# A change to a kernel

A Trainium2 kernel in Tile for eight cores. Each change is traced through the code before it is run; then its result is given, and at the end why.

## The inputs

From the reference program:

~~~python
D_MODEL = 1024
BATCH = 1
SEQ = 1024
DEPTH = 2
ATTN_HEADS = 8
ATTN_HEAD_DIM = 64
ATTN_WIDTH = ATTN_HEADS * ATTN_HEAD_DIM
HGRN_HEADS = 4
HGRN_HEAD_DIM = 128
HGRN_WIDTH = HGRN_HEADS * HGRN_HEAD_DIM
MIX_WIDTH = ATTN_WIDTH + HGRN_WIDTH
IN_PROJ_WIDTH = 3 * ATTN_WIDTH + 4 * HGRN_WIDTH
DILATED_PATTERNS = ((128, 1), (512, 4), (2048, 16))
ROPE_THETA = 10000.0
HGRN_CHUNK = 16
MLP_HIDDEN = 4 * D_MODEL
NORM_EPS = 1e-6
MASK_VALUE = -1e30
kernel_name = 'hymba_hgrn2_dilated_swa_hybrid'
_drawn_inputs = setup_float32
def setup_float32(seed: int = 0) -> dict:
    key = jax.random.key(0)
    ks = jax.random.split(key, 12)
    f32 = jnp.float32
    x = jax.random.normal(ks[0], (BATCH, SEQ, D_MODEL), f32)
    norm_mix = 1.0 + 0.02 * jax.random.normal(ks[1], (DEPTH, D_MODEL), f32)
    w_in = jax.random.normal(ks[2], (DEPTH, D_MODEL, IN_PROJ_WIDTH), f32) * D_MODEL ** -0.5
    attn_out_gain = 1.0 + 0.02 * jax.random.normal(ks[3], (DEPTH, ATTN_WIDTH), f32)
    hgrn_lb_logits = 0.1 * jax.random.normal(ks[4], (DEPTH, HGRN_WIDTH), f32)
    hgrn_out_gain = 1.0 + 0.02 * jax.random.normal(ks[5], (DEPTH, HGRN_HEAD_DIM), f32)
    w_out = jax.random.normal(ks[6], (DEPTH, MIX_WIDTH, D_MODEL), f32) * MIX_WIDTH ** -0.5
    norm_mlp = 1.0 + 0.02 * jax.random.normal(ks[7], (DEPTH, D_MODEL), f32)
    w_up = jax.random.normal(ks[8], (DEPTH, D_MODEL, MLP_HIDDEN), f32) * D_MODEL ** -0.5
    w_down = jax.random.normal(ks[9], (DEPTH, MLP_HIDDEN, D_MODEL), f32) * MLP_HIDDEN ** -0.5
    norm_final = 1.0 + 0.02 * jax.random.normal(ks[10], (D_MODEL,), f32)
    return {'x': x, 'norm_mix': norm_mix, 'w_in': w_in, 'attn_out_gain': attn_out_gain,
            'hgrn_lb_logits': hgrn_lb_logits, 'hgrn_out_gain': hgrn_out_gain,
            'w_out': w_out, 'norm_mlp': norm_mlp, 'w_up': w_up, 'w_down': w_down,
            'norm_final': norm_final}
def setup_float32(seed=0):
    import zlib
    import numpy as np
    out = dict(_drawn_inputs(seed))
    spreads = {}
    factors = {'attn_out_gain': 40.347,
     'hgrn_lb_logits': 29.254,
     'hgrn_out_gain': 66.977,
     'norm_mlp': 9.142,
     'norm_final': 25.133}
    for name, (base, spread) in spreads.items():
        noise = np.random.default_rng([zlib.crc32(name.encode()), seed]).standard_normal(out[name].shape)
        drawn = base * np.exp(spread * noise) if base else spread * noise
        out[name] = __import__('jax').numpy.asarray(drawn.astype(out[name].dtype))
    for name, factor in factors.items():
        out[name] = (out[name] * factor).astype(out[name].dtype)
    return out
def setup_inputs():
    return {k: jnp.asarray(v).astype(jnp.bfloat16) for k, v in setup_float32(0).items()}
~~~

## The kernel

This version passes the check below. Parts that the changes do not touch are left out, as marked.

~~~python
import math
import ml_dtypes
import numpy as np
from concourse import bass, mybir
F32 = mybir.dt.float32
BF16 = mybir.dt.bfloat16
ACTF = mybir.ActivationFunctionType
ALU = mybir.AluOpType
AX = mybir.AxisListType
EPS = 1e-6
NEG = -1e30
GROUPS = [list(range(8))]
LEVELS = (64, 32, 16, 8)
DIAG = 8
FLOOR = math.exp(10.0)
DEPTH = 6
BIAS = {('norm', 0): 11500.0, ('mlp', 1): 5500.0, ('attp', 0): 22200.0, ('norm', 1): 2200.0, ('out', 1): 11500.0, ('qkv', 0): 8000.0, ('out', 0): 6000.0, ('fgate', 1): 8600.0, ('attp', 1): 25000.0, ('mlp', 0): 2000.0, ('state', 0): 6000.0, ('state', 1): 2000.0, ('att', 1): 7300.0, ('fgate', 0): 2000.0, ('qkv', 1): 24200.0, ('pairs', 1): 5400.0, ('att', 0): 2000.0, ('qgate', 1): 12800.0, ('ogate', 0): 700.0, ('ogate', 1): 4500.0, ('pairs', 0): -1500.0}
FILL = 1024
HT = (4096 - FILL) // 8
def input_shard_spec():
    return {"x": (None, ("core_a", "core_b", "hbm"), None)}
def _bf(a):
    return np.asarray(a, dtype=np.float32).astype(ml_dtypes.bfloat16)
def _log_count_split():
    best = None
    for mant in range(128):
        d = float(np.float32(1.0 + mant / 128.0))
        a = float(_bf(math.log(2) / d))
        b = float(_bf(math.log(3) / d))
        err = max(abs(a * d - math.log(2)), abs(b * d - math.log(3)))
        if best is None or err < best[0]:
            best = (err, d, a, b)
    return best[1:]
def _tables():
    d, a2, a3 = _log_count_split()
    val = {0: NEG, 1: 0.0, 2: a2, 3: a3}
    def count(dist):
        c = 0
        if 0 <= dist <= 128:
            c += 1
        if 0 <= dist <= 512 and dist % 4 == 0:
            c += 1
        if 0 <= dist <= 2048 and dist % 16 == 0:
            c += 1
        return c
    by_dist = np.array([val[count(x)] for x in range(-128, 1024)], dtype=np.float32)
    p = np.arange(128)[:, None]
    f = np.arange(128)[None, :]
    mq = np.concatenate([by_dist[128 + 128 * b + p - f] for b in range(7, -1, -1)], axis=1)
    mk = np.concatenate([by_dist[128 + 128 * b + f - p] for b in range(7, -1, -1)], axis=1)
    ident = np.eye(128, dtype=np.float32)
    lv = []
    for h in LEVELS:
        lv.append(((p // (2 * h) == f // (2 * h)) & ((p // h) % 2 == 0) & ((f // h) % 2 == 1)).astype(np.float32))
    lv.append(((p // DIAG == f // DIAG) & (p <= f)).astype(np.float32))
    mq = np.where(mq == np.float32(a2), np.float32(math.log(2)), np.where(mq == np.float32(a3), np.float32(math.log(3)), mq))
    consts = _bf(np.concatenate([ident, ident * d, mq, mk] + lv, axis=1))
    pos = np.arange(1024, dtype=np.float32)
    inv = (np.float32(10000.0) ** (-np.arange(32, dtype=np.float32) / np.float32(32))).astype(np.float32)
# ... lines 60 to 65 left out
class Buf:
    def __init__(self, tag=None, t=None):
        self.tag, self.t, self.acc, self.left, self.slot, self.end = tag, t, [], 0, None, 0.0
    def __getitem__(self, k):
        return self.t[k]
class Op:
    __slots__ = ("eng", "cost", "fn", "deps", "succ", "bufs", "prio", "end", "npend", "bias", "alt")
LAT = {"PE": 190, "ACT": 160, "DVE": 140, "POOL": 150, "CC": 100, "DMA": 2000}
class Plan:
    def __init__(self):
        self.ops, self.tags, self.grp, self.layer, self.filler = [], {}, None, 0, None
    def tag(self, name, n, make):
        self.tags[name] = {"free": [(0.0, i) for i in range(n)], "make": make}
    def op(self, eng, cost, fn, r=(), w=(), alt=None):
        o = Op()
        o.eng, o.cost, o.fn, o.deps, o.succ, o.bufs, o.end = eng, cost, fn, set(), [], set(), None
        for items, wr in ((r, False), (w, True)):
            for it in items:
                b, key = it if isinstance(it, tuple) else (it, None)
                for k2, o2, w2 in b.acc:
                    if (wr or w2) and (key is None or k2 is None or key == k2) and o2 is not o:
                        o.deps.add(o2)
                o.bufs.add(b)
        for items, wr in ((r, False), (w, True)):
            for it in items:
                b, key = it if isinstance(it, tuple) else (it, None)
                b.acc.append((key, o, wr))
        for b in o.bufs:
            b.left += 1
        o.bias, o.alt = BIAS.get((self.grp, self.layer), 0.0), alt
        self.ops.append(o)
        return o
    @staticmethod
    def lat(a, b):
        if a.eng == b.eng:
            return 0 if a.eng in ("PE", "DMA", "POOL") else 60
        return LAT["CC" if a.eng == "POOL" and a.cost > 1200 else a.eng]
    def run(self):
        for o in self.ops:
            for d in o.deps:
                d.succ.append(o)
            o.npend = len(o.deps)
        for o in reversed(self.ops):
            o.prio = o.cost + max([s.prio + self.lat(o, s) for s in o.succ], default=0.0)
        free = {}
        ready = {}
        cand = [o for o in self.ops if not o.npend]
        for o in cand:
            ready[o] = 0.0
        n = 0
        while cand:
            best, opts = {}, []
            for o in cand:
                t0 = ready[o]
                for b in o.bufs:
                    if b.tag is not None and b.slot is None:
                        fl = self.tags[b.tag]["free"]
                        if not fl:
                            break
                        t0 = max(t0, fl[0][0] + 150)
                else:
                    t, use = max(free.get(o.eng, 0.0), t0), (o.eng, o.cost, o.fn)
                    if o.alt is not None:
                        t2 = max(free.get(o.alt[0], 0.0), t0)
                        if t2 + o.alt[1] < t + o.cost:
                            t, use = t2, o.alt
                    opts.append((t, o, use))
                    best[use[0]] = min(t, best.get(use[0], 1e18))
            assert best, "no slot"
            eng = min(best, key=best.get)
            lim = best[eng] + (40 if eng != "DMA" else 0)
            t, o, use = max((c for c in opts if c[2][0] == eng and c[0] <= lim), key=lambda c: c[1].prio + c[1].bias)
            o.eng, o.cost, o.fn = use
            if eng == "PE" and self.filler is not None:
                n_ = int((t - free.get("PE", 400.0) - 150) / 136)
                if n_ > 1:
                    self.filler(n_)
            for b in o.bufs:
                if b.tag is not None and b.slot is None:
                    tg = self.tags[b.tag]
                    _, b.slot = tg["free"].pop(0)
                    b.t = tg["make"](b.slot)
            o.end = t + o.cost
            free[eng] = o.end
            o.fn()
            n += 1
            for b in o.bufs:
                b.left -= 1
                b.end = max(b.end, o.end)
                if b.left == 0 and b.tag is not None:
                    fl = self.tags[b.tag]["free"]
                    fl.append((b.end, b.slot))
                    fl.sort()
            cand.remove(o)
            for s in o.succ:
                s.npend -= 1
                ready[s] = max(ready.get(s, 0.0), o.end + self.lat(o, s))
                if not s.npend:
                    cand.append(s)
        assert n == len(self.ops)
        return max(o.end for o in self.ops)
def cp(cols, n=1):
    return n * max(30.0, 0.53 * cols)
def ca(n, sb=False, acc=False):
    return 52 + 0.833 * n + (42 if sb else 0) + (92 if acc else 0)
def cd(n, rate=1.04):
    return 70 + rate * n
def kernel(tc, ins, outs):
    nc = tc.nc
    V, S, G, T = nc.vector, nc.scalar, nc.gpsimd, nc.tensor
    consts_np, rope_np = _tables()
    nconst = consts_np.shape[1]
    consts_d = nc.inline_tensor(consts_np, name="k_consts")
    rope_d = nc.inline_tensor(rope_np, name="k_rope")
    pid = nc.sync.partition_id()
    P = Plan()
    op = P.op
    x_in = ins["x"]
    w_in, w_out, w_up, w_down = ins["w_in"], ins["w_out"], ins["w_up"], ins["w_down"]
    with (
        tc.sbuf_pool(name="cst", bufs=1) as cst,
        tc.sbuf_pool(name="wk", bufs=1) as wk,
        tc.psum_pool(name="ps", bufs=1) as ps,
    ):
        def sbuf_tag(tag, n, shape, dt):
            P.tag(tag, n, lambda i: wk.tile(list(shape), dt, name=tag, tag="%s_%d" % (tag, i)))
        P.tag("ps", 7, lambda i: ps.tile([128, 512], F32, name="bank", tag="bank%d" % i))
        sbuf_tag("w", 9, [128, 4096], BF16)
        sbuf_tag("xb", 4, [128, 8, 512], BF16)
        sbuf_tag("gain", 2, [128, 1024], BF16)
        sbuf_tag("xr", 3, [128, 1024], F32)
        sbuf_tag("f512", 9, [128, 512], F32)
        sbuf_tag("b512", 18, [128, 512], BF16)
        sbuf_tag("b1k", 8, [128, 1024], BF16)
# ... lines 200 to 203 left out
        def PS():
            return Buf("ps")
        def bf(b):
            return b[:].bitcast(BF16)
        def hs(i):
            return slice(i * 512, (i + 1) * 512)
        warm = ps.tile([128, 512], F32, name="warm", tag="warm")
        def keep_warm(n):
            for _ in range(n):
                T.matmul(warm[:, 0:256], lhsT=zt[:, 0:128], rhs=zt[:, 0:256], start=True, stop=True)
        P.filler = keep_warm
        S.preload_act_table_set("natural_log_exp_and_others")
        x0 = cst.tile([128, 1024], BF16, name="x0")
        nc.sync.dma_start(out=x0[:], in_=x_in[0])
        gsrc = [ins["norm_mix"][0], ins["norm_mlp"][0], ins["norm_mix"][1], ins["norm_mlp"][1], ins["norm_final"][:]]
        con = cst.tile([128, nconst], BF16, name="con")
        ident = con[:, 0:128]
        identd = con[:, 128:256]
        mq = con[:, 256:1280]
        mk = con[:, 1280:2304]
        lvm = con[:, 2304:nconst].rearrange("p (l f) -> p l f", f=128)
        rope = cst.tile([128, 256], BF16, name="rope")
        wdmas = []
        def wdma(out, in_):
            d = nc.sync.dma_start(out=out, in_=in_)
            if len(wdmas) >= DEPTH:
                tc.add_manual_dep(d.ins, wdmas[-DEPTH].ins.name, mybir.DependencyInfo(
                    mybir.DependencyClass.Sync, mybir.DependencyReason.DATA), reason="few weight loads in flight")
            wdmas.append(d)
        Q = Buf()
        def wchunk(src_ap, a, n):
            b = Buf("w")
            def go():
                v = b[:][:, 0:a * n].rearrange("p (a b) -> p a b", a=a)
                for i in range(a):
                    for c in range(0, n, 512):
                        e = min(n, c + 512)
                        wdma(v[:, i, c:e], src_ap[:, i, c:e])
            op("DMA", a * n * 256 / 330, go, w=[b, Q])
            b.view = lambda: b[:][:, 0:a * n].rearrange("p (a b) -> p a b", a=a)
            return b
        def load_in(l, c):
            return wchunk(w_in[l][:, c * 512:(c + 1) * 512].rearrange("(k p) n -> p k n", p=128), 8, 512)
        def load_out(l, c):
            return wchunk(w_out[l][c * 512:(c + 1) * 512, :].rearrange("(k p) n -> p k n", p=128), 4, 1024)
        def load_up(l, c):
            return wchunk(w_up[l][:, c * 512:(c + 1) * 512].rearrange("(k p) n -> p k n", p=128), 8, 512)
        def load_down(l, c):
            return wchunk(w_down[l][c * 512:(c + 1) * 512, :].rearrange("(k p) n -> p k n", p=128), 4, 1024)
        def load_up_tp(l):
            return wchunk(w_up[l][:, bass.ds(pid * HT + FILL, HT)].rearrange("(k p) n -> p k n", p=128), 8, HT)
        def load_down_tp(l):
            return wchunk(w_down[l][bass.ds(pid * HT + FILL, HT), :].rearrange("(k p) n -> p k n", p=128), HT // 128, 1024)
        def load_gain(i):
            b = Buf("gain")
            op("DMA", 800, lambda: nc.sync.dma_start(out=b[:], in_=gsrc[i].unsqueeze(0).to_broadcast([128, 1024])), w=[b, Q])
            return b
        g0 = wk.tile([128, 1024], BF16, name="gain0", tag="gain0")
        nc.scalar.dma_start(out=g0[:], in_=gsrc[0].unsqueeze(0).to_broadcast([128, 1024]))
        nc.scalar.dma_start(out=con[:, 0:256], in_=consts_d[:, 0:256])
        rows16 = cst.tile([16, 128], BF16, name="rows16")
        hgain = cst.tile([128, 2, 128], BF16, name="hgain")
        scn = cst.tile([128, 512], F32, name="scn")
        rv = cst.tile([128, 8, 65], BF16, name="rv")
        rqk = cst.tile([65, 2, 8, 128], BF16, name="rqk")
        one_c = cst.tile([128, 1], F32, name="one_c")
        eps_c = cst.tile([128, 1], F32, name="eps_c")
        zt = cst.tile([128, 512], BF16, name="zt")
        sts = cst.tile([128, 8, 64], F32, name="sts")
        cols = cst.tile([128, 16], F32, name="cols")
        lbs = cst.tile([128, 12], F32, name="lbs")
# ... lines 275 to 284 left out
        B_x0 = Buf(None, x0)
        op("DMA", 1500, lambda: None, w=[B_x0, gain[0], Q])
        for c in (0, 1, 2):
            W[0, c] = load_in(0, c)
            if c == 1:
                op("DMA", 200, lambda: nc.sync.dma_start(out=rope[:], in_=rope_d[bass.ds(pid * 128, 128), :]), w=[B_rope, Q])
        for c in (4, 3):
            W[0, c] = load_in(0, c)
        op("DMA", 1700, lambda: nc.sync.dma_start(out=con[:, 256:nconst], in_=consts_d[:, 256:nconst]), w=[B_mask, Q])
        def small():
            nc.sync.dma_start(out=rows16[0:8, :], in_=ins["hgrn_lb_logits"][:, :].rearrange("l (h p) -> (l h) p", p=128))
            nc.sync.dma_start(out=rows16[8:16, :], in_=ins["attn_out_gain"][:, :].rearrange("l (h p) -> (l h) p", p=128))
            for l in range(2):
                nc.sync.dma_start(out=hgain[:, l, :], in_=ins["hgrn_out_gain"][l].unsqueeze(0).to_broadcast([128, 128]))
        B_r16 = Buf()
        op("DMA", 400, small, w=[B_r16, B_hg, Q])
        for c in (5, 6):
            W[0, c] = load_in(0, c)
        gain[1] = load_gain(1)
        b = PS()
        op("PE", 60, lambda b=b: T.transpose(bf(b)[:, 0:16], rows16[:], ident[0:16, 0:16]), r=[B_r16], w=[b])
        sc = Buf("s")
        sc2 = Buf("s")
        def lb1(b=b):
            V.tensor_copy(out=cols[:], in_=bf(b)[:, 0:16])
            V.tensor_tensor(out=sc[:, 0:4], in0=cols[:, 0:4], in1=cols[:, 4:8], op=ALU.max)
            for i in range(2):
                V.tensor_tensor(out=sc2[:, 4 * i:4 * i + 4], in0=cols[:, 4 * i:4 * i + 4], in1=sc[:, 0:4], op=ALU.subtract)
        op("DVE", 400, lb1, r=[b], w=[sc, sc2, B_lbs])
        op("ACT", 70, lambda: S.activation(sc2[:], sc2[:], ACTF.Exp), w=[sc2])
        def lb2():
            V.tensor_tensor(out=sc[:, 4:8], in0=sc2[:, 0:4], in1=sc2[:, 4:8], op=ALU.add)
            V.reciprocal(out=sc[:, 4:8], in_=sc[:, 4:8])
            V.tensor_tensor(out=lbs[:, 0:4], in0=sc2[:, 4:8], in1=sc[:, 4:8], op=ALU.mult)
            V.tensor_scalar(out=lbs[:, 4:8], in0=lbs[:, 0:4], scalar1=-1.0, scalar2=1.0, op0=ALU.mult, op1=ALU.add)
            V.tensor_scalar(out=lbs[:, 8:12], in0=lbs[:, 4:8], scalar1=-1.0, scalar2=None, op0=ALU.mult)
        op("DVE", 500, lb2, r=[sc2, sc], w=[B_lbs])
        def copy2(n, out, in_, dve, r, w, act=None):
            op("ACT", act or ca(n), lambda: S.copy(out(), in_()), r=r, w=w,
               alt=("DVE", dve, lambda: V.tensor_copy(out=out(), in_=in_())))
        def scale2(n, out, in_, sc, act, dve, r, w):
            op("ACT", act, lambda: S.activation(out(), in_(), ACTF.Copy, scale=sc()), r=r, w=w,
               alt=("DVE", dve, lambda: V.tensor_scalar(out=out(), in0=in_(), scalar1=sc(), scalar2=None, op0=ALU.mult)))
        def mul2(out, a, b, r, w):
            op("DVE", 335, lambda: V.tensor_tensor(out=out(), in0=a(), in1=b(), op=ALU.mult), r=r, w=w,
               alt=("POOL", 1000, lambda: G.tensor_tensor(out=out(), in0=a(), in1=b(), op=ALU.mult)))
        def gained(x, g, f32):
            xg, sq, ss = Buf("b1k"), Buf("b1k"), Buf("s")
            for i in range(2):
                op("DVE", cd(512, 1.04 if f32 else 0.52), lambda i=i: V.tensor_tensor(
                    out=xg[:, hs(i)], in0=x[:, hs(i)], in1=g[:, hs(i)], op=ALU.mult), r=[(x, i), g], w=[(xg, i)])
                op("ACT", ca(512, True, True), lambda i=i: S.activation(
                    sq[:, hs(i)], x[:, hs(i)], ACTF.Square, scale=1.0 / 32.0, accum_out=ss[:, i:i + 1]),
                   r=[(x, i)], w=[(sq, i), (ss, i)])
            return xg, ss
        def inv_rms(ss, power=-0.5):
            rs = Buf("s")
            op("DVE", 70, lambda: V.scalar_tensor_tensor(out=rs[:, 0:1], in0=ss[:, 0:1], scalar=EPS, in1=ss[:, 1:2],
                                                         op0=ALU.add, op1=ALU.add), r=[ss], w=[rs])
            def f():
                S.activation(rs[:, 1:2], rs[:, 0:1], ACTF.Ln)
                S.activation(rs[:, 2:3], rs[:, 1:2], ACTF.Exp, scale=power)
            op("ACT", 250, f, w=[rs])
            return rs
        def transposed(src):
            p, dst = PS(), Buf("b1k")
            for i in range(2):
                def f(i=i):
                    for kt in range(4 * i, 4 * i + 4):
                        T.transpose(bf(p)[:, kt * 128:(kt + 1) * 128], src[:, kt * 128:(kt + 1) * 128], ident)
                op("PE", cp(128, 4), f, r=[(src, i)], w=[(p, i)])
                copy2(512, lambda i=i: dst[:, hs(i)], lambda i=i: bf(p)[:, hs(i)], 331, [(p, i)], [(dst, i)])
            return dst
        def kt_view(hT):
            return hT[:].rearrange("p (a b) -> p a b", a=8)
        def proj_rows(hT, w):
            p = PS()
            for k in range(4):
                def f(k=k):
                    for kt in (2 * k, 2 * k + 1):
                        T.matmul(p[:], lhsT=kt_view(hT)[:, kt, :], rhs=w.view()[:, kt, :], start=kt == 0, stop=kt == 7)
                op("PE", cp(512, 2), f, r=[(hT, k // 2), w], w=[p])
            return p
        def proj_cols(hT, w):
            p = PS()
            for t in range(4):
                def f(t=t):
                    for kt in range(8):
                        T.matmul(p[:, t * 128:(t + 1) * 128], lhsT=w.view()[:, kt, t * 128:(t + 1) * 128],
                                 rhs=kt_view(hT)[:, kt, :], start=kt == 0, stop=kt == 7)
                op("PE", cp(128, 8), f, r=[hT, w], w=[(p, t)])
            return p
        def sigmoid_parts(p, top=float(2.0 ** 60)):
            e, sp, s = Buf("f512"), Buf("f512"), Buf("f512")
            op("ACT", ca(512), lambda: S.activation(e[:], p[:], ACTF.Exp, scale=-1.0), r=[p], w=[e])
            op("DVE", 335, lambda: V.tensor_scalar(out=e[:], in0=e[:], scalar1=top, scalar2=None, op0=ALU.min), w=[e])
            op("ACT", 613, lambda: S.activation(sp[:], e[:], ACTF.Ln, bias=one_c[:]), r=[e], w=[sp])
            op("ACT", 520, lambda: S.activation(s[:], sp[:], ACTF.Exp, scale=-1.0), r=[sp], w=[s])
            return sp, s
        def heads_T(src):
            p, dst = PS(), Buf("b512")
            def f():
                for hd in range(4):
                    T.transpose(bf(p)[:, hd * 128:(hd + 1) * 128], src[:, hd * 128:(hd + 1) * 128], ident)
            op("PE", cp(128, 4), f, r=[src], w=[p])
            copy2(512, lambda: dst[:], lambda: bf(p)[:, 0:512], 331, [p], [dst])
            return dst
        def exchange(cost, pairs, r, w):
            def f():
                ps_ = pairs()
                with tc.collective(replica_groups=GROUPS, shared_outs=[q[0] for q in ps_], sems=1) as cc:
                    (recv,) = cc.sems
                    n = 0
                    for dst, src, pat, sizes in ps_:
                        n += cc.remote_dma_broadcast_einops(dst, src, remote_sem=recv, rearrange=pat, **sizes)
                    cc.wait_inc(recv, n, acquire=[q[0] for q in ps_])
            op("POOL", cost, f, r=r, w=w)
        A2A = "R p S f -> S p R f"
        def h8(b):
            return b[:].rearrange("p (h d) -> p h d", h=8)
        def h4(b):
            return b[:].rearrange("p (h t) -> p h t", h=4)
# ... lines 407 to 410 left out
                op("DVE", 1116, lambda: V.tensor_tensor_scan(out=g[:], data0=scn[:], data1=sp[:], initial=0.0, op0=ALU.mult,
                                                             op1=ALU.subtract), r=[sp], w=[g])
                op("DVE", 335, lambda: V.tensor_scalar(out=kk[:], in0=sg[:], scalar1=-1.0, scalar2=1.0, op0=ALU.mult, op1=ALU.add),
                   r=[sg], w=[kk])
            else:
                lf = Buf("f512")
                def fl():
                    for hd in range(4):
                        sl = slice(hd * 128, (hd + 1) * 128)
                        S.activation(lf[:, sl], sg[:, sl], ACTF.Ln, scale=lbs[:, 4 + hd:5 + hd], bias=lbs[:, hd:hd + 1])
                op("ACT", 4 * 250, fl, r=[sg, B_lbs], w=[lf])
                op("DVE", 1116, lambda: V.tensor_tensor_scan(out=g[:], data0=scn[:], data1=lf[:], initial=0.0, op0=ALU.mult,
                                                             op1=ALU.add), r=[lf], w=[g])
                def fk():
                    for hd in range(4):
                        sl = slice(hd * 128, (hd + 1) * 128)
                        V.tensor_scalar(out=kk[:, sl], in0=sg[:, sl], scalar1=lbs[:, 8 + hd:9 + hd],
                                        scalar2=lbs[:, 4 + hd:5 + hd], op0=ALU.mult, op1=ALU.add)
# ... lines 429 to 431 left out
            def gh():
                return h4(g)
            E, ko, sdec, su, ru, rdec = (Buf("b512"), Buf("b512"), Buf("dec"), Buf("b512"), Buf("b512"), Buf("dec"))
            def fe():
                for hd in range(4):
                    S.activation(h4(E)[:, hd, :], gh()[:, hd, :], ACTF.Exp, scale=-1.0, bias=gh()[:, hd, 127:128])
            op("ACT", 1172, fe, r=[g], w=[E])
            op("DVE", 335, lambda: V.tensor_tensor(out=ko[:], in0=kk[:], in1=E[:], op=ALU.mult), r=[kk, E], w=[ko])
# ... lines 440 to 443 left out
            def fu():
                for hd in range(4):
                    sl = slice(hd * 128, (hd + 1) * 128)
                    T.matmul(pu[:, sl], lhsT=koT[:, sl], rhs=hv[:, sl], start=True, stop=True)
# ... lines 448 to 451 left out
            def scan():
                V.tensor_copy(out=sts[:, 1, :], in_=h8(ru)[:, 0, :])
                for c in range(1, 7):
                    V.scalar_tensor_tensor(out=sts[:, c + 1, :], in0=sts[:, c, :], scalar=rdec[:, c, :], in1=h8(ru)[:, c, :],
                                           op0=ALU.mult, op1=ALU.add)
# ... lines 457 to 466 left out
                def blk(b, nb=nb):
                    return b[:].rearrange("p (n b) -> p n b", n=nb)
                D, E, tt = Buf("f512"), Buf("b512"), Buf("b512")
                def dd(eng, D=D, blk=blk, H=H, nb=nb):
                    eng.tensor_tensor(out=blk(D), in0=blk(g), in1=blk(g)[:, :, H - 1:H].to_broadcast([128, nb, 2 * H]),
                                      op=ALU.subtract)
                op("POOL", 993, lambda dd=dd: dd(G), r=[g], w=[D], alt=("DVE", 602, lambda dd=dd: dd(V)))
                def ex(D=D, E=E, blk=blk, H=H):
                    S.activation(blk(E)[:, :, 0:H], blk(D)[:, :, 0:H], ACTF.Exp, scale=-1.0)
                    S.activation(blk(E)[:, :, H:2 * H], blk(D)[:, :, H:2 * H], ACTF.Exp)
                op("ACT", 614, ex, r=[D], w=[E])
                def mu(E=E, tt=tt, blk=blk, H=H):
                    V.tensor_tensor(out=blk(tt)[:, :, 0:H], in0=blk(kk)[:, :, 0:H], in1=blk(E)[:, :, 0:H], op=ALU.mult)
                    V.tensor_tensor(out=blk(tt)[:, :, H:2 * H], in0=blk(qq)[:, :, H:2 * H], in1=blk(E)[:, :, H:2 * H], op=ALU.mult)
                op("DVE", 410, mu, r=[E, kk, qq], w=[tt])
                if H >= 16:
                    def sub(tt=tt, H=H):
                        for hd in range(4):
                            for b0 in range(0, 128, 2 * H):
                                o = hd * 128 + b0
                                T.matmul(pa[b0:b0 + H, o + H:o + 2 * H], lhsT=tt[:, o:o + H], rhs=tt[:, o + H:o + 2 * H],
                                         start=False, stop=False)
# ... lines 489 to 494 left out
            def blk(b):
                return b[:].rearrange("p (n b) -> p n b", n=nb)
            D, E1, E2, kd_, qd_ = Buf("f512"), Buf("b512"), Buf("b512"), Buf("b512"), Buf("b512")
            def dd(eng):
                eng.tensor_tensor(out=blk(D), in0=blk(g), in1=blk(g)[:, :, DIAG // 2 - 1:DIAG // 2].to_broadcast([128, nb, DIAG]),
                                  op=ALU.subtract)
# ... lines 501 to 507 left out
        def pair_mm(a, b, li):
            p, pm = PS(), Buf("b512")
            def f():
                for hd in range(4):
                    sl = slice(hd * 128, (hd + 1) * 128)
                    T.matmul(p[:, sl], lhsT=a[:, sl], rhs=b[:, sl], start=True, stop=True)
            op("PE", cp(128, 4), f, r=[a, b], w=[p])
            op("DVE", 602, lambda: V.tensor_tensor(out=h4(pm), in0=h4(p), in1=lvm[:, li, :].unsqueeze(1).to_broadcast([128, 4, 128]),
                                                   op=ALU.mult), r=[p, B_mask], w=[pm])
            return pm
        def hgrn_out(l, pms, hv, qi, rst, gg):
            po = PS()
            def f():
                for hd in range(4):
                    sl = slice(hd * 128, (hd + 1) * 128)
                    for li, pm in enumerate(pms):
                        T.matmul(po[:, sl], lhsT=pm[:, sl], rhs=hv[:, sl], start=li == 0, stop=False)
                    T.matmul(po[:, sl], lhsT=qi[:, sl], rhs=rst[:, sl], start=False, stop=True)
            op("PE", cp(128, 16), f, r=pms + [hv, qi, rst], w=[po])
            ss4, sq, pog, rec = Buf("s"), Buf("b512"), Buf("b512"), Buf("b512")
            def fs(lo, hi):
                for hd in range(lo, hi):
                    sl = slice(hd * 128, (hd + 1) * 128)
                    S.activation(sq[:, sl], po[:, sl], ACTF.Square, accum_out=ss4[:, hd:hd + 1])
            op("ACT", 1004, lambda: fs(0, 4), r=[po], w=[sq, ss4])
            op("DVE", 602, lambda: V.tensor_tensor(out=pog[:], in0=po[:], in1=gg[:], op=ALU.mult), r=[po, gg], w=[pog])
            def fl():
                S.activation(ss4[:, 0:4], ss4[:, 0:4], ACTF.Ln, scale=1.0 / 128.0, bias=eps_c[:])
                S.activation(ss4[:, 0:4], ss4[:, 0:4], ACTF.Exp, scale=-0.5)
            op("ACT", 430, fl, w=[ss4])
            def fr():
                for hd in range(4):
                    sl = slice(hd * 128, (hd + 1) * 128)
                    V.tensor_scalar(out=rec[:, sl], in0=pog[:, sl], scalar1=ss4[:, hd:hd + 1], scalar2=None, op0=ALU.mult)
            op("DVE", 420, fr, r=[ss4, pog], w=[rec])
            return heads_T(rec)
        def attention(so):
            for i in range(7, -1, -1):
# ... lines 546 to 549 left out
                for k0, k1 in ch:
                    w_ = (k1 - k0) * 128
                    p, mj, m2 = PS(), Buf("b512"), Buf("sb" if k1 == nk else "s")
                    op("PE", cp(w_), lambda p=p, k0=k0, k1=k1, w_=w_, i=i: T.matmul(
                        p[:, 0:w_], lhsT=rqk[0:64, 0, i, :], rhs=rqk[0:64, 1, k0:k1, :].rearrange("p a b -> p (a b)"),
                        start=True, stop=True), r=[(B_rqk, "d")], w=[p])
                    op("DVE", cd(w_), lambda p=p, mj=mj, m2=m2, m_=m_, k0=k0, k1=k1, w_=w_, i=i: V.tensor_tensor_reduce(
                        out=mj[:, 0:w_], in0=p[:, 0:w_], in1=mq[:, (7 - i + k0) * 128:(7 - i + k1) * 128], scale=1.0,
                        scalar=NEG if m_ is None else m_[:, 0:1], op0=ALU.add, op1=ALU.max, accum_out=m2[:, 0:1]),
                       r=[p, B_mask] + ([m_] if m_ else []), w=[mj, m2])
                    m_ = m2
                P.grp = "attp"
                p = PS()
                op("PE", 70, lambda p=p, m_=m_: T.transpose(bf(p)[64:65, 0:128], m_[:, 0:1], ident), r=[m_], w=[p])
                copy2(128, lambda i=i: rqk[64:65, 0, i, :], lambda p=p: bf(p)[64:65, 0:128], 131, [p], [(B_rqk, i)])
                pT = Buf("b1k")
                for k0, k1 in ch:
                    w_ = (k1 - k0) * 128
                    st = PS()
                    def f(st=st, k0=k0, k1=k1, w_=w_, i=i):
                        T.matmul(st[:, 0:w_], lhsT=identd, rhs=mk[:, (7 - i + k0) * 128:(7 - i + k1) * 128], start=True, stop=False)
                        for kb in range(k0, k1):
                            T.matmul(st[:, (kb - k0) * 128:(kb - k0 + 1) * 128], lhsT=rqk[0:65, 1, kb, :],
                                     rhs=rqk[0:65, 0, i, :], start=False, stop=kb == k1 - 1)
                    op("PE", cp(2 * w_), f, r=[(B_rqk, "d"), (B_rqk, i), B_mask], w=[st])
                    op("ACT", ca(w_), lambda st=st, pT=pT, k0=k0, k1=k1, w_=w_: S.activation(
                        pT[:, k0 * 128:k1 * 128], st[:, 0:w_], ACTF.Exp), r=[st], w=[(pT, k0)])
                pv, rl = PS(), Buf("s")
                def fv(pv=pv, pT=pT, i=i):
                    for kb in range(i + 1):
                        T.matmul(pv[:, 0:65], lhsT=pT[:, kb * 128:(kb + 1) * 128], rhs=rv[:, kb, :], start=kb == 0, stop=kb == i)
                op("PE", cp(80, nk), fv, r=[pT, B_rv], w=[pv])
                op("DVE", 75, lambda pv=pv, rl=rl: V.reciprocal(out=rl[:, 0:1], in_=pv[:, 64:65]), r=[pv], w=[rl])
                scale2(64, lambda i=i: h8(so)[:, i, :], lambda pv=pv: pv[:, 0:64], lambda rl=rl: rl[:, 0:1], 198, 192,
                       [pv, rl], [(so, i)])
        def rope_half(p, rs, i, qk):
            raw, t1, t2 = Buf("b512"), Buf("b512"), Buf("b512")
            scale2(512, lambda: raw[:], lambda: p[:], lambda: rs[:, 2:3], 571, 602, [p, rs], [raw])
            cs = rope[:, i * 128:i * 128 + 64].unsqueeze(1).to_broadcast([128, 8, 64])
            sn = rope[:, i * 128 + 64:i * 128 + 128].unsqueeze(1).to_broadcast([128, 8, 64])
            op("DVE", 335, lambda: V.tensor_tensor(out=h8(t1), in0=h8(raw), in1=cs, op=ALU.mult), r=[raw, B_rope], w=[t1])
            def f():
                V.tensor_tensor(out=h8(t2)[:, :, 0:32], in0=h8(raw)[:, :, 32:64], in1=sn[:, :, 0:32], op=ALU.mult)
                V.tensor_tensor(out=h8(t2)[:, :, 32:64], in0=h8(raw)[:, :, 0:32], in1=sn[:, :, 32:64], op=ALU.mult)
            op("DVE", 404, f, r=[raw, B_rope], w=[t2])
            op("DVE", 335, lambda: V.tensor_tensor(out=qk[:].rearrange("p (h a d) -> p h a d", h=8, a=2)[:, :, i, :],
                                                   in0=h8(t1), in1=h8(t2), op=ALU.add), r=[t1, t2], w=[(qk, "w%d" % i)])
        def mixers(l, x):
            P.layer, P.grp = l, "norm"
            xg, ss = gained(x, gain[2 * l], l == 1)
            hTu = transposed(xg)
            rs = inv_rms(ss)
            qk, sv = Buf("b1k"), Buf("b512")
            P.grp = "qkv"
            pq_ = proj_rows(hTu, W[l, 0])
            pk_ = proj_rows(hTu, W[l, 1])
            pv_ = proj_rows(hTu, W[l, 2])
            rope_half(pq_, rs, 0, qk)
            rope_half(pk_, rs, 1, qk)
            scale2(512, lambda: sv[:], lambda: pv_[:], lambda: rs[:, 2:3], 571, 602, [pv_, rs], [sv])
            sqk, pt = Buf("b1k"), PS()
            for i in range(2):
                def f(i=i):
                    for hd in range(4 * i, 4 * i + 4):
                        T.transpose(bf(pt)[:, hd * 128:(hd + 1) * 128], qk[:, hd * 128:(hd + 1) * 128], ident)
                op("PE", cp(128, 4), f, r=[qk], w=[(pt, i)])
            for i in range(2):
                copy2(512, lambda i=i: sqk[:, hs(i)], lambda i=i: bf(pt)[:, hs(i)], 331, [(pt, i)], [(sqk, i)])
            exchange(3500, lambda: [(rv[:, :, 0:64], h8(sv), A2A, {}),
                                    (rqk[0:64, :, :, :], sqk[:].rearrange("p (h s) -> p h s", h=8),
# ... lines 620 to 623 left out
            for i in range(2):
                op("DVE", 263, lambda i=i: V.tensor_scalar(out=h[:, hs(i)], in0=xg[:, hs(i)], scalar1=rs[:, 2:3], scalar2=None,
                                                           op0=ALU.mult), r=[(xg, i), rs], w=[(h, i)])
            hT = transposed(h)
            pf = proj_cols(hT, W[l, 4])
# ... lines 629 to 638 left out
            op("DVE", 602, lambda: V.scalar_tensor_tensor(out=qq[:], in0=pq[:], scalar=float(128 ** -0.5), in1=sq_[:],
                                                          op0=ALU.mult, op1=ALU.mult), r=[pq, sq_], w=[qq])
            P.grp = "ogate"
            pg = proj_rows(hT, W[l, 6])
            _, sgg = sigmoid_parts(pg)
            gg = Buf("b512")
            op("DVE", 602, lambda: V.tensor_tensor(out=gg[:], in0=pg[:], in1=sgg[:], op=ALU.mult), r=[pg, sgg], w=[gg])
            mul2(lambda: h4(gg), lambda: h4(gg), lambda: hgain[:, l, :].unsqueeze(1).to_broadcast([128, 4, 128]), [B_hg], [gg])
            P.grp = "pairs"
# ... lines 648 to 657 left out
            exchange(1800, lambda: [(h8(ra), h8(so), A2A, {})], [so], [ra])
            xh = Buf("xr")
            for nh in range(2):
                p = PS()
                def f(nh=nh, p=p):
                    for kt in range(4):
                        T.matmul(p[:], lhsT=recT[:, kt * 128:(kt + 1) * 128], rhs=W[l, "oh"].view()[:, kt, hs(nh)],
                                 start=kt == 0, stop=kt == 3)
                op("PE", cp(512, 4), f, r=[recT, W[l, "oh"]], w=[p])
                op("DVE", 602, lambda nh=nh, p=p: V.tensor_tensor(out=xh[:, hs(nh)], in0=p[:], in1=x[:, hs(nh)], op=ALU.add),
                   r=[p, (x, nh)], w=[(xh, nh)])
            sq, rsa = Buf("b512"), Buf("s")
            def fr():
                S.activation(sq[:], ra[:], ACTF.Square, scale=1.0 / math.sqrt(512), accum_out=rsa[:, 0:1])
                S.activation(rsa[:, 1:2], rsa[:, 0:1], ACTF.Ln, bias=eps_c[:])
                S.activation(rsa[:, 2:3], rsa[:, 1:2], ACTF.Exp, scale=-0.5)
            op("ACT", 900, fr, r=[ra], w=[sq, rsa])
            p, aT = PS(), Buf("b512")
            def ft(p=p):
                for kt in range(4):
                    T.transpose(bf(p)[:, kt * 128:(kt + 1) * 128], ra[:, kt * 128:(kt + 1) * 128], ident)
            op("PE", cp(128, 4), ft, r=[ra], w=[p])
            op("DVE", 602, lambda p=p: V.tensor_tensor(
                out=h4(aT), in0=bf(p)[:, 0:512].rearrange("p (a b) -> p a b", a=4),
                in1=cols[:, 8 + 4 * l:12 + 4 * l].unsqueeze(2).to_broadcast([128, 4, 128]), op=ALU.mult), r=[p, B_lbs], w=[aT])
            for nh in range(2):
                p = PS()
                def f(nh=nh, p=p):
                    for kt in range(4):
                        T.matmul(p[:], lhsT=aT[:, kt * 128:(kt + 1) * 128], rhs=W[l, "oa"].view()[:, kt, hs(nh)],
                                 start=kt == 0, stop=kt == 3)
                op("PE", cp(512, 4), f, r=[aT, W[l, "oa"]], w=[p])
                op("DVE", 662, lambda nh=nh, p=p: V.scalar_tensor_tensor(
                    out=xh[:, hs(nh)], in0=p[:], scalar=rsa[:, 2:3], in1=xh[:, hs(nh)], op0=ALU.mult, op1=ALU.add),
                   r=[p, rsa], w=[(xh, nh)])
            return xh
        NT = HT // 128
        def relu2(p, out_ap, out_item):
            rl_ = Buf("b512")
            op("ACT", ca(512), lambda: S.activation(rl_[:], p[:], ACTF.Relu), r=[p], w=[rl_])
            op("DVE", 335, lambda: V.tensor_tensor(out=out_ap(), in0=rl_[:], in1=rl_[:], op=ALU.mult), r=[rl_], w=[out_item])
        def mlp(l, x2):
            P.grp = "mlp"
            xg, ss = gained(x2, gain[2 * l + 1], True)
            hT2 = transposed(xg)
            rs = inv_rms(ss, -1.0)
            hA = [Buf("xb") for _ in range(2)]
            def ag():
                with tc.collective(replica_groups=GROUPS, shared_outs=[t[:] for t in hA], sems=2) as cc:
                    for i in range(2):
                        n = cc.remote_dma_broadcast_einops(
                            hA[i][:].rearrange("p r (a f) -> p r a f", a=4), kt_view(hT2)[:, 4 * i:4 * i + 4, :],
                            remote_sem=cc.sems[i], repeat="R p a f -> S p R a f")
                    for i in range(2):
                        cc.wait_inc(cc.sems[i], n, acquire=[hA[i][:]])
            tok = Buf()
            op("POOL", 4000, ag, r=[hT2], w=[hA[0], tok, (hA[1], "x")])
            op("POOL", 2900, lambda: None, r=[tok], w=[hA[1]])
            wuf, wut, wdt, wdf = W[l, "uf"], W[l, "ut"], W[l, "dt"], W[l, "df"]
            actf = []
            for c in range(2):
                p, a_ = PS(), Buf("b512")
                for t in range(4):
                    def f(t=t, c=c, p=p):
                        for kt in range(8):
                            T.matmul(p[:, t * 128:(t + 1) * 128], lhsT=wuf[c].view()[:, kt, t * 128:(t + 1) * 128],
                                     rhs=kt_view(hT2)[:, kt, :], start=kt == 0, stop=kt == 7)
                    op("PE", cp(128, 8), f, r=[hT2, wuf[c]], w=[(p, t)])
                relu2(p, lambda a_=a_: a_[:], a_)
                actf.append(a_)
            acts = Buf("acts")
            pus = [[PS() for _ in range(2)] for _ in range(NT)]
            for kh in range(2):
                for hf in range(2):
                    for t in range(NT):
                        def f(kh=kh, hf=hf, t=t):
                            for kt in range(4 * kh, 4 * kh + 4):
                                T.matmul(pus[t][hf][:], lhsT=wut.view()[:, kt, t * 128:(t + 1) * 128],
                                         rhs=hA[kh][:].rearrange("p r (a f) -> p r a f", a=4)[:, 4 * hf:4 * hf + 4, kt - 4 * kh, :],
                                         start=kt == 0, stop=kt == 7)
                        op("PE", cp(512, 4), f, r=[hA[kh], wut], w=[pus[t][hf]])
            for hf in range(2):
                for t in range(NT):
                    relu2(pus[t][hf], lambda t=t, hf=hf: acts[:, t, hs(hf)], (acts, (t, hf)))
            rcs = []
            for nh in range(2):
                part, rc = Buf("xb"), Buf("xb")
                for r in range(8):
                    p = PS()
                    def f(r=r, nh=nh, p=p):
                        for t in range(NT):
                            T.matmul(p[:], lhsT=acts[:, t, r * 128:(r + 1) * 128], rhs=wdt.view()[:, t, hs(nh)],
                                     start=t == 0, stop=t == NT - 1)
                    op("PE", cp(512, NT), f, r=[(acts, (t, r // 4)) for t in range(NT)] + [wdt], w=[p])
                    copy2(512, lambda r=r, part=part: part[:, r, :], lambda p=p: p[:], 602, [p], [(part, r)])
                exchange(4300, lambda part=part, rc=rc: [(rc[:], part[:], A2A, {})], [part], [rc])
                rcs.append(rc)
            x3 = Buf("xr")
            for nh in range(2):
                p = PS()
                def f(nh=nh, p=p):
                    for t in range(8):
                        T.matmul(p[:], lhsT=actf[t // 4][:, (t % 4) * 128:(t % 4 + 1) * 128], rhs=wdf[t // 4].view()[:, t % 4, hs(nh)],
                                 start=t == 0, stop=False)
                op("PE", cp(512, 8), f, r=actf + wdf, w=[p])
                def f2(nh=nh, p=p):
                    for r in range(8):
                        T.matmul(p[:], lhsT=ident, rhs=rcs[nh][:, r, :], start=False, stop=r == 7)
                op("PE", cp(512, 8), f2, r=[rcs[nh]], w=[p])
                op("DVE", 662, lambda nh=nh, p=p: V.scalar_tensor_tensor(
                    out=x3[:, hs(nh)], in0=p[:], scalar=rs[:, 2:3], in1=x2[:, hs(nh)], op0=ALU.mult, op1=ALU.add),
                   r=[p, rs, (x2, nh)], w=[(x3, nh)])
            return x3
        def loads_mlp(l):
            W[l, "uf"] = [load_up(l, c) for c in range(2)]
            W[l, "ut"] = load_up_tp(l)
            W[l, "dt"] = load_down_tp(l)
            W[l, "df"] = [load_down(l, c) for c in range(2)]
        W[0, "oh"] = load_out(0, 1)
        W[0, "oa"] = load_out(0, 0)
        loads_mlp(0)
        gain[2] = load_gain(2)
        for c in (0, 1, 2, 4, 3, 5, 6):
            W[1, c] = load_in(1, c)
        gain[3] = load_gain(3)
        W[1, "oh"] = load_out(1, 1)
        W[1, "oa"] = load_out(1, 0)
        loads_mlp(1)
        gain[4] = load_gain(4)
        x = B_x0
        for l in range(2):
            x = mlp(l, mixers(l, x))
        xg, ss = gained(x, gain[4], True)
        rs = inv_rms(ss)
        y = Buf("b1k")
        ov = outs[0][0].rearrange("(r p) f -> p r f", p=128)
        for nh in range(2):
            op("DVE", 263, lambda nh=nh: V.tensor_scalar(out=y[:, hs(nh)], in0=xg[:, hs(nh)], scalar1=rs[:, 2:3], scalar2=None,
                                                         op0=ALU.mult), r=[(xg, nh), rs], w=[(y, nh)])
            yv = Buf("xb")
            def fy(nh=nh, yv=yv):
                with tc.collective(replica_groups=GROUPS, shared_outs=[yv[:]], sems=1) as cc:
                    (recv,) = cc.sems
                    n = cc.remote_dma_broadcast_einops(yv[:], y[:, hs(nh)], remote_sem=recv, repeat="R p f -> S p R f")
                    cc.wait_inc(recv, n, acquire=[yv[:]])
            op("POOL", 4000, fy, r=[(y, nh)], w=[yv])
            op("DMA", 3200, lambda nh=nh, yv=yv: nc.sync.dma_start(out=ov[:, :, hs(nh)], in_=yv[:]), r=[yv], w=[Q])
        ET = mybir.EngineType
        with tc.manual_schedule(engines={ET.PE, ET.Activation, ET.DVE, ET.Pool, ET.SP}):
            P.run()
~~~

## The check

Each version is built for the chip and then run in the instruction-level simulator with its race detector on. The run must end, and the outputs must be finite and agree with the reference within bounds. A version can fail by a data race, a semaphore race, a deadlock, NaN or inf, wrong values, a read of memory that it has not written, or a refusal by the build. The simulator fills memory that was never written with NaN and refuses most reads of bytes that still belong to an earlier tile. Tile gives a tile its slot at its first write; tiles of one tag take their slots in the order in which the code first writes them, while other ready work may be reordered; a deadlock over slots is found when the kernel is built.

## Change 1, to the kernel above

~~~diff
--- before.py
+++ after.py
@@ -2,6 +2,7 @@
 import ml_dtypes
 import numpy as np
 from concourse import bass, mybir
+from concourse.libnrt import PhysicalAddress, get_dma_mask_from_physical, logical_to_physical_core_id
 F32 = mybir.dt.float32
 BF16 = mybir.dt.bfloat16
 ACTF = mybir.ActivationFunctionType
@@ -137,7 +138,7 @@
             t, o, use = max((c for c in opts if c[2][0] == eng and c[0] <= lim), key=lambda c: c[1].prio + c[1].bias)
             o.eng, o.cost, o.fn = use
             if eng == "PE" and self.filler is not None:
-                n_ = int((t - free.get("PE", 400.0) - 150) / 136)
+                n_ = int((t - max(free.get("PE", 0.0), 2700.0) - 150) / (136 if t > 6000 else 213))
                 if n_ > 1:
                     self.filler(n_)
             for b in o.bufs:
@@ -752,21 +753,31 @@
                     copy2(512, lambda r=r, part=part: part[:, r, :], lambda p=p: p[:], 602, [p], [(part, r)])
                 exchange(4300, lambda part=part, rc=rc: [(rc[:], part[:], A2A, {})], [part], [rc])
                 rcs.append(rc)
-            x3 = Buf("xr")
+            x3, acc = Buf("xr"), Buf("f512")
+            op("DVE", 602, lambda: V.tensor_tensor(out=acc[:], in0=rcs[0][:, 0, :], in1=rcs[0][:, 1, :], op=ALU.add),
+               r=[rcs[0]], w=[acc])
+            for r in range(2, 8):
+                op("DVE", 602, lambda r=r: V.tensor_tensor(out=acc[:], in0=rcs[0][:, r, :], in1=acc[:], op=ALU.add),
+                   r=[rcs[0]], w=[acc])
+            op("DVE", 602, lambda: V.scalar_tensor_tensor(out=acc[:], in0=acc[:], scalar=rs[:, 2:3], in1=x2[:, hs(0)],
+                                                          op0=ALU.mult, op1=ALU.add), r=[rs, (x2, 0)], w=[acc])
             for nh in range(2):
                 p = PS()
-                def f(nh=nh, p=p):
-                    for t in range(8):
-                        T.matmul(p[:], lhsT=actf[t // 4][:, (t % 4) * 128:(t % 4 + 1) * 128], rhs=wdf[t // 4].view()[:, t % 4, hs(nh)],
-                                 start=t == 0, stop=False)
-                op("PE", cp(512, 8), f, r=actf + wdf, w=[p])
-                def f2(nh=nh, p=p):
-                    for r in range(8):
-                        T.matmul(p[:], lhsT=ident, rhs=rcs[nh][:, r, :], start=False, stop=r == 7)
-                op("PE", cp(512, 8), f2, r=[rcs[nh]], w=[p])
-                op("DVE", 662, lambda nh=nh, p=p: V.scalar_tensor_tensor(
-                    out=x3[:, hs(nh)], in0=p[:], scalar=rs[:, 2:3], in1=x2[:, hs(nh)], op0=ALU.mult, op1=ALU.add),
-                   r=[p, rs, (x2, nh)], w=[(x3, nh)])
+                for th in range(2):
+                    def f(nh=nh, p=p, th=th):
+                        for t in range(4 * th, 4 * th + 4):
+                            T.matmul(p[:], lhsT=actf[t // 4][:, (t % 4) * 128:(t % 4 + 1) * 128],
+                                     rhs=wdf[t // 4].view()[:, t % 4, hs(nh)], start=t == 0, stop=nh == 0 and t == 7)
+                    op("PE", cp(512, 4), f, r=[actf[th], wdf[th]], w=[p])
+                if nh:
+                    def f2(p=p):
+                        for r in range(8):
+                            T.matmul(p[:], lhsT=ident, rhs=rcs[1][:, r, :], start=False, stop=r == 7)
+                    op("PE", cp(512, 8), f2, r=[rcs[1]], w=[p])
+                base = (lambda: x2[:, hs(1)], (x2, 1)) if nh else (lambda: acc[:], acc)
+                op("DVE", 662, lambda nh=nh, p=p, base=base: V.scalar_tensor_tensor(
+                    out=x3[:, hs(nh)], in0=p[:], scalar=rs[:, 2:3], in1=base[0](), op0=ALU.mult, op1=ALU.add),
+                   r=[p, rs, base[1]], w=[(x3, nh)])
             return x3
         def loads_mlp(l):
             W[l, "uf"] = [load_up(l, c) for c in range(2)]
@@ -790,18 +801,30 @@
         xg, ss = gained(x, gain[4], True)
         rs = inv_rms(ss)
         y = Buf("b1k")
-        ov = outs[0][0].rearrange("(r p) f -> p r f", p=128)
         for nh in range(2):
             op("DVE", 263, lambda nh=nh: V.tensor_scalar(out=y[:, hs(nh)], in0=xg[:, hs(nh)], scalar1=rs[:, 2:3], scalar2=None,
                                                          op0=ALU.mult), r=[(xg, nh), rs], w=[(y, nh)])
-            yv = Buf("xb")
-            def fy(nh=nh, yv=yv):
-                with tc.collective(replica_groups=GROUPS, shared_outs=[yv[:]], sems=1) as cc:
-                    (recv,) = cc.sems
-                    n = cc.remote_dma_broadcast_einops(yv[:], y[:, hs(nh)], remote_sem=recv, repeat="R p f -> S p R f")
-                    cc.wait_inc(recv, n, acquire=[yv[:]])
-            op("POOL", 4000, fy, r=[(y, nh)], w=[yv])
-            op("DMA", 3200, lambda nh=nh, yv=yv: nc.sync.dma_start(out=ov[:, :, hs(nh)], in_=yv[:]), r=[yv], w=[Q])
+        yv = [Buf("xb"), Buf("xb")]
+        ov = outs[0][0].rearrange("(r p) f -> p r f", p=128)
+        def gather():
+            with tc.collective(replica_groups=GROUPS, shared_outs=[b[:] for b in yv], sems=2) as cc:
+                for arm in tc.SwitchCoreId([mybir.EngineType.Pool]):
+                    rank = arm.logical % 8
+                    me = int(arm) % 128
+                    root = logical_to_physical_core_id(arm.logical - rank, arm.node_id_4)
+                    pa = PhysicalAddress.from_phys(root, node_id=arm.node_id_4)
+                    mask = get_dma_mask_from_physical(me, root)
+                    for nh in range(2):
+                        cc.remote_dma(yv[nh][:, rank, :], y[:, hs(nh)], remote_sem=cc.sems[nh], pid=pa.pnc, routing_id=pa.rid,
+                                      dma_engine_mask=mask)
+                    if rank == 0:
+                        masks = [get_dma_mask_from_physical(logical_to_physical_core_id(arm.logical + r, arm.node_id_4), root)
+                                 for r in range(8)]
+                        for nh in range(2):
+                            cc.wait_inc(cc.sems[nh], sum(bin(m).count("1") for m in masks), acquire=[yv[nh][:]])
+        op("POOL", 3000, gather, r=[y], w=yv)
+        for nh in range(2):
+            op("DMA", 3200, lambda nh=nh: nc.sync.dma_start(out=ov[:, :, hs(nh)], in_=yv[nh][:]), r=[yv[nh]], w=[Q])
         ET = mybir.EngineType
         with tc.manual_schedule(engines={ET.PE, ET.Activation, ET.DVE, ET.Pool, ET.SP}):
             P.run()
~~~

### Trace

1. Hunks in order.
   - Import: three names from `concourse.libnrt`. No memory is touched.
   - Filler count: `n_` now starts from `max(free.get("PE", 0.0), 2700.0)` and divides by 136 or 213. It touches only the number of matmuls into `warm`.
   - MLP tail: a new `acc` from tag `f512`, eight DVE ops on `rcs[0]`, the `wdf` matmuls split by `th`, and the identity matmuls kept only for `nh == 1`.
   - Final gather: one POOL op with two collective semaphores, two `xb` tiles, and per-core arms that send to a root. Two stores of `yv` follow.

2. Filler. For a first PE op at t = 2000 the count is (2000-2700-150)/213, negative, so nothing is issued. At t = 5000 with PE free at 0 it is int(2150/213) = 10. At t = 8000 with PE free at 7000 it is int(850/136) = 6. Each is `T.matmul(warm[:, 0:256], lhsT=zt[:, 0:128], rhs=zt[:, 0:256], start=True, stop=True)`. The tile `warm` has its own tag beside the seven banks, and no printed line reads it. The fill of `zt` is among lines left out and is unchanged. The count changes timing only.

3. `acc` arithmetic. The first op writes `acc` = block 0 + block 1 of `rcs[0]`; the loop then adds r = 2, a middle r = 5, and the last r = 7. That covers all eight blocks once. The next op makes `acc = acc*rs + x2[:, hs(0)]`. For `nh == 0` the final op gives `p*rs + acc`, which is rs·(p + sum) + x2, the old formula. For `nh == 1`, `base` is `x2[:, hs(1)]` and the eight blocks still enter PSUM through `ident`. `base` is bound as a lambda default, so each op keeps its own. The values agree.

4. Are these operands legal and ordered? `acc` is fp32 [128, 512] in SBUF, `rcs[0]` is bf16 in SBUF, and each op has at most one PSUM input (`p`). All start at partition 0, so the two-quadrant hang on DVE does not arise. The in-place add uses exactly the same address for input and output. Every later `acc` op lists `w=[acc]`, so `Plan.op` links it to the previous one; `lat` adds time on DVE, and Tile supplies the semaphore. `rs` is listed in `r` where it is first read. The dependency lists close this.

5. PSUM flags. For `nh == 0`, `th` = 0 issues t = 0..3, with start at t = 0; `th` = 1 issues t = 4..7, with stop at t = 7. For `nh == 1` no stop appears at t = 7, and `f2` goes on with `start=False` to r = 7. All ops name `w=[p]` without a key, so they keep sequence, and `p` is a whole bank of its own. The Trainium skill, on the PSUM page, says a first matmul clears the bits of its bank and later ones add. No other group shares that bank while it is open.

6. Can slots run out? `pus` needs six banks (NT = 384/128 = 3, two halves). If both tail banks are taken early, five remain. Each `pus` bank completes on its own once its two kh ops and `relu2` run, so a sixth then gets a slot; the old code also had two tail banks. `acc` takes one of nine `f512` slots and leaves after the `nh == 0` sum, which waits on no later `f512` tile. No cycle is visible.

7. Final op bookkeeping. `r=[y]` has key None, so both `(y, 0)` and `(y, 1)` writes precede `gather`. `w=yv` takes two of four `xb` slots; the last MLP's `part` and `rc` tiles have no later reader than the sums leading to `x3`, on which `y` depends. Both `b.t` are set before `o.fn()`.

8. Arms on the sending side. A core with rank 0 sends `y[:, hs(nh)]` to `yv[nh][:, 0, :]` on the root. Rank 3 sends to `yv[nh][:, 3, :]`, and rank 7 to block 7. Each piece is [128, 512] bf16 on both sides. `root` comes from `arm.logical - rank`, the group's first core. Blocks are disjoint, and each half increments its own `cc.sems[nh]`. The wait count is the sum of mask bits over r = 0..7, one mask per sender with the same `(sender, root)` arguments as its send, if `int(arm) % 128` is that physical id. The unprinted builder holds the increment per mask bit; nothing printed contradicts it. Two semaphores keep one half's arrivals from filling the other's count.

9. Root receive side. `cc.wait_inc(..., acquire=[yv[nh][:]])` stands inside `if rank == 0`. On the root, the stores follow POOL's op through `r=[yv[nh]]`. All eight blocks have arrived by then, so the root's `ov` gets 8 × 128 rows × 512 columns per half: complete.

10. Other cores. What writes `yv` on rank 3? Its own `remote_dma` has `pid=pa.pnc, routing_id=pa.rid` of the root, so the bytes land in the root's SBUF. No other core targets rank 3, because every arm computes the same group root. Rank 3 also has no `wait_inc` and no `acquire`. The old code used `remote_dma_broadcast_einops` with `repeat="R p f -> S p R f"`, which filled `yv` on every core, followed by an unconditional wait. Both went away for ranks 1 to 7.

11. Is `yv` read there? The line `op("DMA", 3200, lambda nh=nh: nc.sync.dma_start(out=ov[:, :, hs(nh)], in_=yv[nh][:]), r=[yv[nh]], w=[Q])` is outside the switch, with no rank condition. Rank 3 therefore reads 128 partitions × 8 × 512 bf16, twice. Those `xb` slots last held `hA`, `part` or `rc` tiles from the MLP; `make` creates a new tile over the same tag, so the bytes belong to an earlier tile. Could `shared_outs` count as the write? It declares the destination, and Tile may record a write at build time, but no instruction moves data into these bytes on ranks 1 to 7. The simulator's stated rule refuses such a read.

12. Could it be harmless? If only the root's output is compared, the stale rows would not matter for values, but the read itself still executes on seven cores. If all outputs are compared, they are wrong as well. A pass would need the simulator to treat the declared shared output as valid on a core that received nothing, and only the root's output to count.

13. Weighing. The MLP rewrite, PSUM flags, slots and counts close. The remaining fault lies in step 11: on every schedule, cores other than the root store a `yv` tile that nothing filled, and the wait that used to guard it is gone. A wrong-values outcome comes after this, since the read is met first. The forecast is a refused read of memory that still holds another tile's data, with the builder's handling of `shared_outs` and the choice of compared core as the main uncertainty.

Verdict before the run: it reads memory that it has not written, or goes out of bounds (chance of passing: 42 in 100).

### Result

The version read memory that it had not written, or went out of bounds.

~~~text
concourse.bass_interp.WorkerFailure: Worker process crashed during simulation: 2 (exit code 1), 3 (exit code 1), 4 (exit code 1), 5 (exit code 1), 6 (exit code 1), 7 (exit code 1), 8 (exit code 1)
Worker 2 raised RuntimeError: Attempt to read data for sbuf tensor xb_2520 (id: 335) accessed memory that's potentially conflicting with
- xb_2379 (line 192, id: 324)
(The other workers' errors are in this exception's `raised`, and on stderr.)
~~~

## Trying a fix

Step 11 names the fault: workers 2 to 8 are the seven non-root cores, and worker 2 reads `xb_2520` over bytes of `xb_2379`. A repair can put the two `ov` stores under the same root condition as the receive; broadcasting again would undo the gather.

~~~diff
--- before.py
+++ after.py
@@ -824,6 +824,10 @@
                             cc.wait_inc(cc.sems[nh], sum(bin(m).count("1") for m in masks), acquire=[yv[nh][:]])
         op("POOL", 3000, gather, r=[y], w=yv)
-        for nh in range(2):
-            op("DMA", 3200, lambda nh=nh: nc.sync.dma_start(out=ov[:, :, hs(nh)], in_=yv[nh][:]), r=[yv[nh]], w=[Q])
+        def store():
+            for arm in tc.SwitchCoreId([mybir.EngineType.SP]):
+                if arm.logical % 8 == 0:
+                    for nh in range(2):
+                        nc.sync.dma_start(out=ov[:, :, hs(nh)], in_=yv[nh][:])
+        op("DMA", 6400, store, r=yv, w=[Q])
         ET = mybir.EngineType
         with tc.manual_schedule(engines={ET.PE, ET.Activation, ET.DVE, ET.Pool, ET.SP}):
~~~

Only the root now reads `yv`, after the join of the gather's arms, so each store waits for the largest announced count of its half. The other seven cores never read their unfilled tiles. The new risks are a second switch whose other arms are empty, and a check that compares the output of every core, since seven now write none. The second risk weighs most, because the gather itself supplies full rows only to the root. Chance of passing: 66 in 100.

The patched version passed the check.

The pass confirms that the gather, its counts and a second switch with empty arms work. It also shows that the check asks no `ov` rows of the other seven cores. The patch cures the fault: no core reads a `yv` tile that it was not sent. It gives up the output on those seven, which the gather never supplied. The patched version was not run on a chip. No printed place needs the same mend.

## Why change 1 failed

The rule that decides the case is the check's: most reads of bytes that still belong to an earlier tile are refused, and this store's read is one of them. Waiting is not the issue, since a dependent after the join waits for the largest count, padded on the other arms; those stores wait, but for no data.

In the passing kernel the same store was protected by the `repeat="R p f -> S p R f"` push, which filled `yv` on every core.

On a chip the unconditional store would copy stale bytes into the outputs of the other seven cores, so only the checker objects, if they are unused.

The trace in hindsight. The forecast was right. Steps 10 and 11 decided it: no peer targets rank 3, yet its store reads `yv`.

Step 1's "eight DVE ops on `rcs[0]`" overcounts: seven of the eight new ops read `rcs[0]`, and the eighth reads only `acc`, `rs` and `x2`.

Step 4 is false in "Every later `acc` op lists `w=[acc]`": the closing `nh == 0` op has it in `r=[p, rs, base[1]]`.

Step 9's "the stores follow POOL's op through `r=[yv[nh]]`. All eight blocks have arrived by then" misplaces the guard: here `wait_inc` holds no engine; `acquire` makes the store wait.

Step 10's "Both went away for ranks 1 to 7" and step 13's "the wait that used to guard it is gone" are wrong about the wait: the push is gone, but the join pads the other arms' count, and the store still waits.

The failing run settles step 11: `shared_outs` does not count as a write in the simulator. The patched version's pass settles the question in step 12 of which outputs count: the other seven cores' need not be written. Step 8's count rested on an unprinted builder; the pass bears it out.

To carry over. When a broadcast becomes a gather to one core, check on every other core what later reads the destination tile, since its wait may still be met while no byte was written there.
